# Average pooling over flat DRAM: new block schedule with three input buffers, two output buffers, packed small blocks at the tail, and stores on two DMA queues

A Trainium2 kernel in Tile, reviewed for correctness before it was run.

## The reference

~~~python
import numpy as np
def setup_inputs():
    return {
        "x": np.random.randn(64, 256, 8192).astype(np.float32),
        "kernel_size": 4,
        "stride": 4,
    }
def reference(x: np.ndarray, kernel_size: int, stride: int) -> np.ndarray:
    batch, channels, length = x.shape
    out_len = (length - kernel_size) // stride + 1
    output = np.zeros((batch, channels, out_len), dtype=np.float32)
    for i in range(out_len):
        start = i * stride
        output[:, :, i] = np.mean(x[:, :, start : start + kernel_size], axis=2)
    return output
import numpy as _np_drawn
_drawn = setup_inputs
def setup_inputs():
    _np_drawn.random.seed(22242034)
    return _drawn()
~~~

## The kernel before

This version passed the check below.

~~~python
from contextlib import ExitStack
import concourse.bass as bass
import concourse.tile as tile
from concourse import mybir
from concourse._compat import with_exitstack
LOADS = 4
LAST_CUTS = 4
@with_exitstack
def kernel_body(
    ctx: ExitStack,
    tc: tile.TileContext,
    x: bass.AP,
    kernel_size: bass.AP,
    stride: bass.AP,
    out: bass.AP,
):
    nc = tc.nc
    K, S = int(kernel_size), int(stride)
    assert K == S == 4
    B, C, L = x.shape
    P = nc.NUM_PARTITIONS
    add = mybir.AluOpType.add
    dt = x.dtype
    per = B * C * L // P
    W = 16384
    G = W * LOADS
    V = W // K
    groups = per // G
    assert per == groups * G
    xf = x.flatten_outer_dims()
    of = out.flatten_outer_dims()
    rows = G // L
    R = P * rows
    def xg(g):
        return xf[g * R : (g + 1) * R].rearrange("(p f) m -> p (f m)", f=rows)
    def og(g):
        return of[g * R : (g + 1) * R].rearrange("(p f) m -> p (f m)", f=rows)
    pin = ctx.enter_context(tc.tile_pool(name="xin", bufs=2))
    pout = ctx.enter_context(tc.tile_pool(name="res", bufs=1))
    state = {}
    def load(g, l, a, b):
        if a == 0:
            state["xt"] = pin.tile([P, W], dt, name="xt")
        xt = state["xt"]
        nc.sync.dma_start(out=xt[:, a:b], in_=xg(g)[:, l * W + a : l * W + b])
        return xt
    def sums(xt, ot, l, a, b, cuts, scale_on_dve=False):
        h = (a, (a + b) // 2)
        nc.vector.tensor_tensor(
            out=xt[:, h[0] : h[1]], in0=xt[:, a:b:2], in1=xt[:, a + 1 : b : 2], op=add
        )
        n = (b - a) // K
        for c in range(cuts):
            lo, hi = c * n // cuts, (c + 1) * n // cuts
            o = ot[:, l * V + a // K + lo : l * V + a // K + hi]
            nc.vector.tensor_tensor(
                out=o,
                in0=xt[:, a + 2 * lo : a + 2 * hi : 2],
                in1=xt[:, a + 2 * lo + 1 : a + 2 * hi : 2],
                op=add,
            )
            if scale_on_dve:
                nc.vector.tensor_scalar(
                    out=o, in0=o, scalar1=1.0 / K, scalar2=None, op0=mybir.AluOpType.mult
                )
            else:
                nc.scalar.mul(o, o, 1.0 / K)
    def store(g, ot, a, b):
        nc.sync.dma_start(out=og(g)[:, a:b], in_=ot[:, a:b])
    todo = [(g, l) for g in range(groups) for l in range(LOADS)]
    last = todo[-1]
    pieces = [W // 2, W // 4, W // 8, W // 16, W // 16]
    tiles = {}
    ot = None
    tiles[0] = load(*todo[0], 0, W)
    tiles[1] = load(*todo[1], 0, W)
    for k, (g, l) in enumerate(todo[:-1]):
        if l == 0:
            held, ot = ot, pout.tile([P, G // K], dt, name="ot")
        sums(tiles.pop(k), ot, l, 0, W, LAST_CUTS if l == LOADS - 1 else 1)
        if l == LOADS - 1:
            store(g, ot, 0, G // K)
        if k + 2 < len(todo) - 1:
            tiles[k + 2] = load(*todo[k + 2], 0, W)
        elif k + 2 == len(todo) - 1:
            n = pieces[0]
            lt = load(*last, 0, n)
            store(g, ot, 0, (l + 1) * V)
            for w in pieces[1:]:
                load(*last, n, n + w)
                n += w
    g, l = last
    store(g, ot, (l - 1) * V, l * V)
    edges = [sum(pieces[:i]) for i in range(len(pieces) + 1)]
    for a, b in zip(edges[:3], edges[1:4]):
        sums(lt, ot, l, a, b, 1)
    store(g, ot, l * V, l * V + edges[3] // K)
    for a, b in zip(edges[3:-1], edges[4:]):
        sums(lt, ot, l, a, b, 1, scale_on_dve=True)
    store(g, ot, l * V + edges[3] // K, (l + 1) * V)
_INS = ['x', 'kernel_size', 'stride']
_OUTS = [((64, 256, 2048), 'float32')]
_NUMBERS = {'kernel_size': 4, 'stride': 4}
def kernel(**inputs):
    import numpy as _np
    import concourse.bacc as _bacc
    import concourse.tile as _tile
    from concourse import mybir as _mybir
    from concourse.bass_utils import run_bass_kernel_spmd as _run
    nc = _bacc.Bacc("TRN2", target_bir_lowering=False, num_devices=1)
    arrays, args = {}, []
    for name in _INS:
        if name in _NUMBERS:
            args.append(_NUMBERS[name])
            continue
        a = _np.ascontiguousarray(inputs[name])
        if a.dtype.kind in "iu":
            a = a.astype(_np.int64)
        arrays[f"in_{name}_dram"] = a
        args.append(nc.dram_tensor(f"in_{name}_dram", a.shape, _mybir.dt.from_np(a.dtype), kind="ExternalInput").ap())
    for i, (shape, dtype) in enumerate(_OUTS):
        dt = _mybir.dt.from_np(_np.dtype(dtype))
        args.append(nc.dram_tensor(f"out_{i}_dram", shape, dt, kind="ExternalOutput").ap())
    with _tile.TileContext(nc) as tc:
        kernel_body(tc, *args)
    r = _run(nc, [arrays], core_ids=[0])
    got = tuple(r.results[0][f"out_{i}_dram"] for i in range(len(_OUTS)))
    return got[0]
~~~

## The change

The kernel averages non-overlapping windows of four along a flattened tensor. It cuts the data into one small head block, many full blocks of 14336 columns per partition, and five shrinking tail blocks that share one tile. Three input slots let loads run ahead of the adds, and two output slots let stores overlap the next block. Most stores are issued from the Activation queue so that they do not sit behind loads on the Sync queue.

~~~diff
--- before.py
+++ after.py
@@ -2,10 +2,13 @@
 import concourse.bass as bass
 import concourse.tile as tile
 from concourse import mybir
 from concourse._compat import with_exitstack
-LOADS = 4
-LAST_CUTS = 4
+FULL = 14336
+BUFS_IN = 3
+BUFS_OUT = 2
+HEAD = (2048,)
+TAIL = (6144, 4096, 2048, 1280, 768)
 @with_exitstack
 def kernel_body(
     ctx: ExitStack,
     tc: tile.TileContext,
@@ -17,88 +20,63 @@
     nc = tc.nc
     K, S = int(kernel_size), int(stride)
     assert K == S == 4
     B, C, L = x.shape
+    assert L % K == 0
     P = nc.NUM_PARTITIONS
+    dt = x.dtype
     add = mybir.AluOpType.add
-    dt = x.dtype
-    per = B * C * L // P
-    W = 16384
-    G = W * LOADS
-    V = W // K
-    groups = per // G
-    assert per == groups * G
-    xf = x.flatten_outer_dims()
-    of = out.flatten_outer_dims()
-    rows = G // L
-    R = P * rows
-    def xg(g):
-        return xf[g * R : (g + 1) * R].rearrange("(p f) m -> p (f m)", f=rows)
-    def og(g):
-        return of[g * R : (g + 1) * R].rearrange("(p f) m -> p (f m)", f=rows)
-    pin = ctx.enter_context(tc.tile_pool(name="xin", bufs=2))
-    pout = ctx.enter_context(tc.tile_pool(name="res", bufs=1))
-    state = {}
-    def load(g, l, a, b):
-        if a == 0:
-            state["xt"] = pin.tile([P, W], dt, name="xt")
-        xt = state["xt"]
-        nc.sync.dma_start(out=xt[:, a:b], in_=xg(g)[:, l * W + a : l * W + b])
-        return xt
-    def sums(xt, ot, l, a, b, cuts, scale_on_dve=False):
-        h = (a, (a + b) // 2)
+    xf = x.rearrange("b c l -> (b c l)")
+    of = out.rearrange("b c l -> (b c l)")
+    rest = B * C * L // P - sum(HEAD) - sum(TAIL)
+    assert rest % FULL == 0
+    blocks = [(w, i == 0) for i, w in enumerate(HEAD)]
+    blocks += [(FULL, True)] * (rest // FULL)
+    blocks += [(w, i == 0) for i, w in enumerate(TAIL)]
+    n = len(blocks)
+    first = n - len(TAIL)
+    pin = ctx.enter_context(tc.tile_pool(name="xin", bufs=BUFS_IN))
+    pout = ctx.enter_context(tc.tile_pool(name="res", bufs=BUFS_OUT))
+    xs, begins = {}, [0]
+    for w, _ in blocks:
+        begins.append(begins[-1] + w)
+    def load(i):
+        w, fresh = blocks[i]
+        if fresh:
+            load.tile, load.at = pin.tile([P, FULL], dt, name="xt"), 0
+        a = load.at
+        load.at += w
+        src = xf[P * begins[i] : P * begins[i + 1]].rearrange("(p m) -> p m", p=P)
+        xs[i] = load.tile[:, a : a + w]
+        nc.sync.dma_start(out=xs[i], in_=src)
+    def means(i):
+        w, fresh = blocks[i]
+        if fresh:
+            means.tile, means.at = pout.tile([P, FULL // K], dt, name="ot"), 0
+        a = means.at
+        means.at += w // K
+        o, xt = means.tile[:, a : a + w // K], xs.pop(i)
+        nc.vector.tensor_tensor(out=xt[:, : w // 2], in0=xt[:, ::2], in1=xt[:, 1::2], op=add)
         nc.vector.tensor_tensor(
-            out=xt[:, h[0] : h[1]], in0=xt[:, a:b:2], in1=xt[:, a + 1 : b : 2], op=add
+            out=o, in0=xt[:, : w // 2 : 2], in1=xt[:, 1 : w // 2 : 2], op=add
         )
-        n = (b - a) // K
-        for c in range(cuts):
-            lo, hi = c * n // cuts, (c + 1) * n // cuts
-            o = ot[:, l * V + a // K + lo : l * V + a // K + hi]
-            nc.vector.tensor_tensor(
-                out=o,
-                in0=xt[:, a + 2 * lo : a + 2 * hi : 2],
-                in1=xt[:, a + 2 * lo + 1 : a + 2 * hi : 2],
-                op=add,
+        if i == n - 1:
+            nc.vector.tensor_scalar(
+                out=o, in0=o, scalar1=1.0 / K, scalar2=None, op0=mybir.AluOpType.mult
             )
-            if scale_on_dve:
-                nc.vector.tensor_scalar(
-                    out=o, in0=o, scalar1=1.0 / K, scalar2=None, op0=mybir.AluOpType.mult
-                )
-            else:
-                nc.scalar.mul(o, o, 1.0 / K)
-    def store(g, ot, a, b):
-        nc.sync.dma_start(out=og(g)[:, a:b], in_=ot[:, a:b])
-    todo = [(g, l) for g in range(groups) for l in range(LOADS)]
-    last = todo[-1]
-    pieces = [W // 2, W // 4, W // 8, W // 16, W // 16]
-    tiles = {}
-    ot = None
-    tiles[0] = load(*todo[0], 0, W)
-    tiles[1] = load(*todo[1], 0, W)
-    for k, (g, l) in enumerate(todo[:-1]):
-        if l == 0:
-            held, ot = ot, pout.tile([P, G // K], dt, name="ot")
-        sums(tiles.pop(k), ot, l, 0, W, LAST_CUTS if l == LOADS - 1 else 1)
-        if l == LOADS - 1:
-            store(g, ot, 0, G // K)
-        if k + 2 < len(todo) - 1:
-            tiles[k + 2] = load(*todo[k + 2], 0, W)
-        elif k + 2 == len(todo) - 1:
-            n = pieces[0]
-            lt = load(*last, 0, n)
-            store(g, ot, 0, (l + 1) * V)
-            for w in pieces[1:]:
-                load(*last, n, n + w)
-                n += w
-    g, l = last
-    store(g, ot, (l - 1) * V, l * V)
-    edges = [sum(pieces[:i]) for i in range(len(pieces) + 1)]
-    for a, b in zip(edges[:3], edges[1:4]):
-        sums(lt, ot, l, a, b, 1)
-    store(g, ot, l * V, l * V + edges[3] // K)
-    for a, b in zip(edges[3:-1], edges[4:]):
-        sums(lt, ot, l, a, b, 1, scale_on_dve=True)
-    store(g, ot, l * V + edges[3] // K, (l + 1) * V)
+        else:
+            nc.scalar.mul(o, o, 1.0 / K)
+        return o
+    def store(engine, i, o):
+        dst = of[P * begins[i] // K : P * begins[i + 1] // K]
+        engine.dma_start(out=dst.rearrange("(p m) -> p m", p=P), in_=o)
+    loaded = 0
+    for i in range(n):
+        while loaded < n and (loaded < i + BUFS_IN or loaded > first):
+            load(loaded)
+            loaded += 1
+        o = means(i)
+        store(nc.sync if i in (first - 1, first) else nc.scalar, i, o)
 _INS = ['x', 'kernel_size', 'stride']
 _OUTS = [((64, 256, 2048), 'float32')]
 _NUMBERS = {'kernel_size': 4, 'stride': 4}
 def kernel(**inputs):
~~~

## The check

The check is the build for the chip, then a run in the instruction-level simulator with its race detector on. The run must end, and the outputs must be finite and agree with the reference within bounds. The ways it can end:

A. it passes
B. a data race: two accesses to the same memory (SBUF, PSUM or DRAM) that nothing orders, a PSUM bank conflict among them
C. a semaphore race: a wait that different increments can meet, or an increment or clear that is not ordered with a wait and can change what the wait sees
D. deadlock or hang: instructions wait on each other for ever, whether the build finds the cycle, the simulator stops, or the run times out
E. NaN or inf turns up in an output or on the way
F. wrong values: finite, but they differ from the reference by more than the check allows
G. a read of memory that was never written or still holds another tile's data, or an access out of bounds
H. the build refuses the kernel: no space, an operand or instruction that the hardware rules do not allow, or a check of the builder such as low-precision accumulation
I. the chip stops the program with an error

## The review, before the run

**Block arithmetic.** Each partition holds 64·256·8192/128 = 1048576 elements. `rest` is 1048576 − 2048 − 14336 = 1032192 = 72·14336, so the assert holds. This gives n = 1 + 72 + 5 = 78 and `first` = 73. The tail widths sum to 14336, exactly `FULL`, and their outputs sum to 3584 = `FULL // K`. The packed tail therefore stays inside one input tile and one output tile.

**Space.** Input takes 3·57344 bytes and output 2·14336, which is 200704 bytes or 196 KiB per partition. The Trainium skill's SBUF page gives about 208 KiB usable on trn2, so this fits. The old version used 192 KiB.

**Input slots.** At trip 0 blocks 0, 1 and 2 are loaded. At trip i the loop adds block i+2, which needs the slot of block i−1, whose `means(i-1)` has already been emitted. At trip 71 block 73 opens the tail tile in the slot of block 70. Then `loaded > first` holds and blocks 74 to 77 load into the same tile without a new allocation. The live tiles are those of 71, 72 and the tail, which is three. No tile waits for a reader that comes later in the code.

**Output slots.** `ot` of block i+2 waits for the store of block i, issued after its `mul`. At most two are live, `means.tile` and the trailing `o` included. The tail's five pieces use disjoint columns of one tile.

**Ordering between engines.** The Sync DMA writes `xt`, DVE reads it and overwrites its first half, and the second add reads that half. ACT scales `o` in place, and the DMA reads it. Every access goes through a pool tile slice, so Tile generates the waits, including the one between ACT's `mul` and the store on ACT's own queue. Stores 72 and 73 on Sync follow all loads in code order, so they cannot block a load that they depend on.

**In-place add.** `out=xt[:, : w // 2]` with inputs `::2` and `1::2` writes element j after reading 2j and 2j+1. This is the pattern that passed before. The Trainium skill's VectorE page limits fp32 `tensor_tensor` to one element per cycle, so no second port writes ahead. The final `tensor_scalar` has identical input and output.

**Slices.** The code re-slices a tile slice with open steps. All widths are multiples of 4, so `::2` and `1::2` both give w/2, and the second pair both give w/4. A DMA row is at most 57344 bytes over 128 partitions.

**Layout.** Input offset P·begins + p·w + 4k maps to output P·begins/4 + p·w/4 + k. Since L % 4 == 0, no window crosses a row. Output ranges are disjoint and cover everything. Every column read has been loaded.

**Numerics.** Two fp32 adds and a multiply by 0.25 are unchanged.

**Least trusted place.** The tail trips 71 to 77 mix one shared input tile, one shared output tile, two store queues and two scaling engines. The counts above close it.

Chances: A 93%, B 1.5%, C 1%, D 1.5%, E 0.3%, F 0.7%, G 0.5%, H 1.3%, I 0.2%.

Forecast: A

## The result

The version passed the check. It also gave the right result on a Trainium2 chip.

## Why

The version passed in the simulator and gave the right result on a chip. What follows explains that by reading. No run shown leaves a part out, so the slips below are not run.

**Input slots.** The loop condition `loaded < i + BUFS_IN` stops after block i+2 on trip i. With three slots, block i+2 takes the slot of block i−1, and `means(i-1)` stands earlier in the code. Trip 71 starts with `loaded` at 73, so it loads block 73 into the slot of block 70. After that `loaded > first` is true, and blocks 74 to 77 follow into the same tile without a new `pin.tile`.

Written as `loaded >= first`, the condition would already fire on trip 70. Block 73 would then be loaded while `means(70)`, the reader of the slot it needs, still lay ahead in the code. Whether the build would get past that is not run.

**Output slots.** With two slots, `ot` of block i+2 reuses the slot of block i. The store of block i was emitted two trips earlier, on an engine that does not need block i+2 to reach it. On the Activation stream, the `mul` and store of one block come before the `mul` of the next. Stores 72 and 73 go to Sync, but every load, 77 included, is emitted on trip 71 or before, so neither store stands in front of a load.

**Packed tail.** The five widths sum to 14336, which is `FULL`, and their outputs sum to `FULL // K`. `load.at` and `means.at` give each piece its own columns. Later loads therefore never touch the columns that DVE is folding, and one piece's store never reads columns that another piece's `mul` writes. The assert tests only `rest % FULL == 0`. A `TAIL` summing to 28672 would also satisfy it, and the pieces would run past the end of the tile.

**In-place add.** `out=xt[:, : w // 2]` writes element j when elements 2j and 2j+1 are being read, and all later reads lie above j. This needs a single ascending pass. The Trainium skill's VectorE page says fp32 `tensor_tensor` runs at one element per cycle and cannot split its work over two ports. The version before used the same fold and passed.

**Order within a block.** The load, two adds, scale and store of a block all go through slices of pool tiles, so Tile generates the waits. This includes the one between `nc.scalar.mul(o, o, 1.0 / K)` and the DMA issued from the same engine, and the one between the last block's `tensor_scalar` on DVE and its store from Activation.

**Layout.** Load and store cut the same flat range with the same `p=P`: one by `P * begins[i]`, the other by that divided by K. Every width and every `begins` entry is a multiple of 4, and L is too, so no window crosses a partition piece or a row. If the tail had been stored as one range with a single `p m` split while being loaded in five, outputs would have landed in the wrong places.

**Space.** Three input slots and two output slots take 196 KiB per partition. A third output slot would make 210 KiB, above the roughly 208 KiB that the skill's SBUF page gives as usable.

The evidence does not show which waits were emitted, or whether the new schedule is faster.

## On a chip

In general a simulator pass can leave open how silicon treats a fold whose output overlaps its inputs, and a read straight after a write on one engine. The Trainium skill's VectorE page reports wrong results on trn2 for an overlapping two-port copy and stale same-engine reads without a semaphore. Here the chip run also came out right, which covers this code at these shapes.

## The review in hindsight

The forecast was right. The deciding step was counting slots by trip: "At trip 71 block 73 opens the tail tile in the slot of block 70", followed by the remark that blocks 74 to 77 need no new allocation. That is the only trip that emits loads further ahead than `BUFS_IN` allows, and the numbers 73 and 78 settle it.

The check that the tail widths "sum to 14336, exactly `FULL`" mattered as much, because the assert in the code does not enforce it.

The output-slot paragraph states that block i+2 waits for the store of block i but does not follow the Activation stream, where stores and `mul` share one in-order engine. That the store of block i is emitted before the `mul` of the next block is what closes the question, and it could have been said. The conclusion does not change.

## What to carry to other kernels

When a load loop runs ahead of its consumers, find the trip where the run-ahead condition changes, and check that each new tile's slot was last read by code already emitted. When several pieces are packed into one tile, add up their widths by hand, since an assert on the remainder may not bound the sum. When stores move to an engine that also computes, read that engine's stream in order and confirm that no store waits on something emitted behind it.
